# A change to a kernel

A Trainium2 kernel in Tile. Each change is traced through the code before it is run; then its result is given, and at the end why.

## The inputs

From the reference program:

~~~python
D_MODEL = 1024
BATCH = 1
SEQ = 256
DEPTH = 2
N_META = 16
CHUNK = 128
PAD = CHUNK - N_META
EPS = 1e-6
NEG_INF = -1e30
D_FF = 2816
FOX_HEADS = 8
FOX_DIM = 64
FOX_W = FOX_HEADS * FOX_DIM
GDN_HEADS = 4
GDN_DK = 128
GDN_DV = 128
GDN_CONV = 4
GDN_QKW = GDN_HEADS * GDN_DK
GDN_VW = GDN_HEADS * GDN_DV
GDN_QKV = 2 * GDN_QKW + GDN_VW
HYB_SIZES = (FOX_W, FOX_W, FOX_W, FOX_HEADS, GDN_QKV, GDN_HEADS, GDN_HEADS, GDN_VW)
HYB_IN = 3 * FOX_W + FOX_HEADS + GDN_QKV + 2 * GDN_HEADS + GDN_VW
MIX_W = FOX_W + GDN_VW
RWKV_HEAD = 64
RWKV_HEADS = D_MODEL // RWKV_HEAD
RWKV_DECAY_LORA = 64
RWKV_A_LORA = 64
RWKV_GATE_LORA = 160
RWKV_GN_EPS = 64e-5
_first_inputs = first_inputs
_narrow_inputs = first_inputs
ATTN_HEADS = 8
HEAD_DIM = 64
ATTN_W = ATTN_HEADS * 2 * HEAD_DIM
Q_BLOCK = 128
LRU_W = D_MODEL
LRU_BLOCKS = 8
LRU_BW = LRU_W // LRU_BLOCKS
LRU_C = 8.0
CONV_W = 4
N_BRANCH = 2
IN_COLS = 3 * ATTN_W + 2 * LRU_W + N_BRANCH * D_MODEL
PEER_HEADS = 8
N_KEYS = 128
def setup_inputs(seed=0):
    out = dict(first_inputs(seed))
    for name, value in second_inputs(seed + 1).items():
        if name != "x":
            out[name + "_2"] = value
    return out
def setup_inputs(seed=0):
    import zlib
    import numpy as np
    out = dict(_drawn_inputs(seed))
    spreads = {}
    factors = {'lambda_qk_2': 3.553,
     'subln_g_2': 29.877,
     'conv_b_2': 6.587,
     'gate_a_b_2': 23.674,
     'gate_x_b_2': 22.879}
    for name, (base, spread) in spreads.items():
        noise = np.random.default_rng([zlib.crc32(name.encode()), seed]).standard_normal(out[name].shape)
        drawn = base * np.exp(spread * noise) if base else spread * noise
        out[name] = __import__('jax').numpy.asarray(drawn.astype(out[name].dtype))
    for name, factor in factors.items():
        out[name] = (out[name] * factor).astype(out[name].dtype)
    return out
~~~

## The kernel

This version passes the check below. Parts that the changes do not touch are left out, as marked.

~~~python
import math
from contextlib import ExitStack, contextmanager
import numpy as np
import concourse.bass as bass
import concourse.tile as tile
from concourse import mybir
# ... lines 7 to 12 stand in the diff
AF = mybir.ActivationFunctionType
OP = mybir.AluOpType
AX = mybir.AxisListType
PSUM = bass.MemoryType.PSUM
P = 128
KT = 8
T1 = 272
NM = 16
# ... lines 21 to 28 left out
class Core:
    def __init__(self, tc, ctx, a):
# ... lines 31 to 33 left out
        self.wp = ctx.enter_context(tc.tile_pool(name="wp", bufs=2))
        self.xp = ctx.enter_context(tc.tile_pool(name="xp", bufs=2))
        self.tp = ctx.enter_context(tc.tile_pool(name="tp", bufs=3))
        self.ps = ctx.enter_context(tc.tile_pool(name="ps", bufs=4, space=PSUM))
        self.n, self.active, self.due, self.ahead = 0, [], [], []
# ... lines 39 to 47 left out
    def pmm(self, shape=(P, 512), tag="mm", bufs=3):
        return self.ps.tile(list(shape), F32, name=self.nm(tag), tag=tag, bufs=bufs)
    def wload(self, src, n, rows=P):
        nc = self.nc
        if self.ahead:
            return self.ahead.pop()
        w = self.wp.tile([P, n], F32, name=self.nm("w"), tag="w", bufs=WB)
        nc.sync.dma_start(w[:rows], src)
        hi, lo = [], []
        for s in range(0, n, 512):
            e = min(n, s + 512)
            wh = self.wp.tile([P, e - s], F32R, name=self.nm("wh"), tag="wh", bufs=4)[:rows]
            wl = self.wp.tile([P, e - s], F32R, name=self.nm("wl"), tag="wl", bufs=4)[:rows]
            self.at_s = nc.scalar.copy(wh, w[:rows, s:e])
            self.at_v = nc.vector.tensor_tensor(wl, w[:rows, s:e], wh, op=OP.subtract)
            hi.append(wh)
            lo.append(wl)
        return Halves(hi), Halves(lo)
# ... lines 66 to 78 left out
    def mm3(self, out, wh, wl, xh, xl, start, stop):
        mm = self.nc.tensor.matmul
        mm(out, wh, xh, start=start, stop=False)
        mm(out, wh, xl, start=False, stop=False)
        self.at_t = mm(out, wl, xh, start=False, stop=stop)
    def split(self, src, T, tag, bufs=2):
# ... lines 85 to 90 left out
    def rstd(self, h, T, n, eps, defer=lambda i, f: f()):
# ... lines 92 to 100 left out
        N = len(tiles)
# ... lines 102 to 112 left out
        def rows():
# ... lines 114 to 123 left out
        V = self.nc.vector
        i = r.bitcast(I32)
        V.tensor_scalar(i, m.bitcast(I32), 1, None, op0=OP.logical_shift_right)
        V.tensor_scalar(i, i, -1, 0x5F3759DF, op0=OP.mult, op1=OP.add)
        for _ in range(3):
# ... lines 129 to 131 left out
    def prep(self, h, g, T, eps=1e-6):
# ... lines 133 to 142 left out
    def cols(self, src, name, n=KT):
# ... lines 144 to 146 left out
    def ffn(self, h, g, w_in, w_out, T, lo=0):
        with ExitStack() as ctx:
            self._ffn(ctx, h, g, w_in, w_out, T, lo)
    def _ffn(self, ctx, h, g, w_in, w_out, T, lo):
# ... lines 151 to 153 left out
        N = T - lo
# ... lines 155 to 171 left out
        for j in range(22):
            ps = []
            for s in range(2):
                self.tick()
                wh, wl = self.wload(w_in[j, s], KT * P)
# ... lines 177 to 183 left out
        for m in range(KT):
            p = self.pmm()
            for q0, q1 in ((0, 8), (8, 15), (15, 22)):
                wh, wl = self.wload(w_out[m, :, q0 * P : q1 * P], (q1 - q0) * P)
# ... lines 188 to 192 left out
    K, M = w.shape
# ... lines 194 to 197 left out
    T, D = x.shape
# ... lines 199 to 253 left out
class Block1(Core):
# ... lines 255 to 278 left out
        nc.scalar.activation(e, e, AF.Exp, scale=-1.0)
# ... lines 280 to 291 left out
        nc, a, T = self.nc, self.a, T1
        with ExitStack() as ctx:
            self._hybrid(ctx, h, g)
    def _hybrid(self, ctx, h, g):
        nc, a, T = self.nc, self.a, T1
        hp = ctx.enter_context(self.tc.tile_pool(name=self.nm("hy"), bufs=1))
        V, S, G, M, TR = nc.vector, nc.scalar, nc.gpsimd, nc.tensor.matmul, nc.tensor.transpose
        nm, after, tick = self.nm, self.after, self.tick
        def ht(shape, name, dt=F32, tag=None, bufs=1):
            return hp.tile(list(shape), dt, name=nm(name), tag=tag or name, bufs=bufs)
        psm = lambda: self.pmm(tag="sm", bufs=4)
        ident, ones = self.ident, self.ones
        xh, xl, r = self.prep(h, g, T)
        mask = self.konst(hp, "mask", U8, 12)
# ... lines 306 to 320 left out
        og = self.cols_in(hp, a["hyb_o_gain"], 1)
        V.tensor_scalar(og, og, 0.5, None, op0=OP.mult)
# ... lines 323 to 327 left out
        def proj(j):
            tick()
            wh, wl = self.wload(a["hyb_w"][j], KT * P)
# ... lines 331 to 336 left out
        cols, lg = ht([P, 3, 12], "cols"), ht([P, 3, 12], "lg")
# ... lines 338 to 515 left out
        def gate(hd):
            p = proj(12 + hd)
            z = ht([P, T], "cy", bufs=2)
            V.tensor_tensor(z, p, r, op=OP.mult)
            th = ht([P, T], "cth", bufs=2)
            S.activation(th, z, AF.Tanh, scale=0.5)
            V.scalar_tensor_tensor(gz[:, hd], th, 1.0, z, op0=OP.add, op1=OP.mult)
# ... lines 523 to 534 left out
        oh, ol = [ht([P, 4, T], "ofh", F32R, tag="rawq")], [ht([P, 4, T], "ofl", F32R, tag="rawk")]
        def chunk(i):
            n = TILES[i][1]
            LT, N = lt[i], Ns[i]
            Tt, X = ht([P, 4, n], f"ivt{i}"), ht([P, 4, n], f"ivx{i}")
            yield from self.inverse(LT[:n], N[:n], Tt[:n], X[:n], mask, n, 4, int(math.log2(n)), psm)
        o_g = ht([P, 4, T], "og", tag="rawv")
        def recur():
            st = None
            for i, (t0, n) in enumerate(TILES):
# ... lines 545 to 577 left out
                if i < 2:
                    st = s2
# ... lines 580 to 605 left out
        def attend(j, i):
# ... lines 607 to 609 left out
            L = ht([P, 2, T], "L", bufs=3)
# ... lines 611 to 669 left out
        for m in range(KT):
            wh, wl = self.wload(a["hyb_w_out"][m], KT * P)
# ... lines 672 to 680 left out
    def inverse(self, LT, N, Tt, X, mask, n, H, levels, psm):
        nc = self.nc
        V, S, M = nc.vector, nc.scalar, nc.tensor.matmul
        ident = self.ident[:n, :n]
        v3 = lambda p: p[:n, : H * n].rearrange("p (a b) -> p a b", a=H)
        mk = lambda b, t=0: mask[:n, (7 * t + b) * P : (7 * t + b) * P + n].unsqueeze(1).to_broadcast([n, H, n])
        def flip(dst, src):
            p = psm()
            for q in range(H):
                nc.tensor.transpose(p[:n, q * n : (q + 1) * n], src[:, q], ident)
            S.copy(dst, v3(p))
        S.copy(N, ident.unsqueeze(1).to_broadcast([n, H, n]))
        V.copy_predicated(N, mk(0), LT)
        yield
        flip(Tt, N)
        yield
        for b in range(1, levels):
            p = psm()
            for q in range(H):
                M(p[:n, q * n : (q + 1) * n], LT[:, q], Tt[:, q], start=True, stop=True)
            S.copy(X, v3(p))
            yield
            p = psm()
            last = b == levels - 1
            for q in range(H):
                M(p[:n, q * n : (q + 1) * n], *((X[:, q], N[:, q]) if last else (N[:, q], X[:, q])), start=True, stop=True)
            if last:
                V.copy_predicated(N, mk(b), v3(p))
            else:
                V.copy_predicated(Tt, mk(b, 1), v3(p))
                yield
                flip(N, Tt)
                yield
    def base(self, LT, N, Tt, L, id64, mask, H):
        V, S = self.nc.vector, self.nc.scalar
# ... lines 716 to 741 stand in the diff
    def together(self, tasks, width, until=None, aside=None, once=False):
        active = self.active
        while tasks or active:
            while tasks and len(active) < width:
                active.append(tasks.pop(0))
            for t in list(active):
                if next(t, self) is self:
                    active.remove(t)
            if aside is not None and next(aside, self) is self:
                aside = None
            if once or until is not None and until not in active and until not in tasks:
                break
        for _ in aside or ():
            pass
    def weave(self, *parts):
        parts = [[g, n, 0] for g, n in zip(parts[::2], parts[1::2])]
        while parts:
            t = min(parts, key=lambda t: (t[2] + 0.5) / t[1])
            t[2] += 1
            if next(t[0], self) is self:
# ... lines 762 to 765 left out
    def _rwkv(self, ctx, h, g):
        nc, a, T = self.nc, self.a, T1
        V, S, G, M, TR = nc.vector, nc.scalar, nc.gpsimd, nc.tensor.matmul, nc.tensor.transpose
        nm = self.nm
        psm = lambda: self.pmm(tag="sm", bufs=4)
        op_ = ctx.enter_context(self.tc.tile_pool(name=nm("ro"), bufs=1))
        def mk(pool):
            def f(shape, name, dt=F32, tag=None, bufs=1):
                return pool.tile(list(shape), dt, name=nm(name), tag=tag or name, bufs=bufs)
            return f
        ot = mk(op_)
        NT = 256
# ... lines 778 to 790 left out
        BK = [ot([P, 4, P], f"BK{m}") for m in range(8)]
        AR = [ot([P, 4, P], f"AR{m}") for m in range(8)]
# ... lines 793 to 811 left out
        def project(name, m, x, n0):
            wh, wl = self.wload(a[name][m], KT * P)
# ... lines 814 to 817 left out
        with ExitStack() as c1:
# ... lines 819 to 845 left out
            def lora(name, n, x, lo=0):
                wh, wl = self.wload(a[name], KT * n)
# ... lines 848 to 964 left out
        with ExitStack() as c2_:
            p2 = c2_.enter_context(self.tc.tile_pool(name=nm("r2"), bufs=1))
            t2 = mk(p2)
            mask = self.konst(p2, "mask64", U8)
            gm = self.konst(p2, "gm")
            id64 = t2([P, 64], "id64")
            V.tensor_tensor(id64, ident[:, :64], ident[:, 64:], op=OP.add)
            halves = lambda t: t.rearrange("p (q r y) -> p r q y", r=2, y=64)
            four = lambda p: p[:, :256].rearrange("p (a b) -> p a b", a=4)
            def values():
                for m in range(KT):
                    wh, wl = self.wload(a["rwkv_w_v"][m], KT * P)
                    yield
                    p = self.pmm()
                    for k in range(KT):
                        self.mm3(p[:, :T], wh[:, k * P : (k + 1) * P], wl[:, k * P : (k + 1) * P], xv[0][k], xv[1][k], k == 0, k == KT - 1)
                        if k == 3:
                            yield
                    S.copy(vf[m], p[:, :T])
                    yield
            LK = t2([P, 16, 16], "LK0")[32:48]
            N0 = t2([P, 4, 64], "N0")
            def first():
                p = psm()
                for m in range(KT):
                    bcast(p[:, m * NM : (m + 1) * NM], rh[:, :NM], rl[:, :NM], m)
                x = c0[:, :, 0:3:2]
                V.tensor_tensor(x, x, p[:, :P].rearrange("p (m y) -> p m y", m=8).unsqueeze(2).to_broadcast([P, 8, 2, NM]), op=OP.mult)
                yield
                LT, Tt, X = (t2([P, 4, 64], f"{t}f") for t in ("LT", "Tt", "X"))
                for r_ in range(2):
                    b0 = 64 * r_
                    pl, pt, pk = psm(), psm(), psm()
                    V.memset(pl[:, :P], 0.0)
                    V.memset(pt[:, :P], 0.0)
                    for e in range(8):
                        q, j = 32 * (e % 4), e // 4
                        s = slice(j * 64 + q % 64, j * 64 + q % 64 + 16)
                        b_, k_, a_ = (c0[b0 : b0 + 64, e, x] for x in range(3))
                        M(pl[q : q + 16, s], b_, a_, start=True, stop=True)
                        M(pt[q : q + 16, s], a_, b_, start=True, stop=True)
                        M(pk[32:48, e * 16 : (e + 1) * 16], k_, a_, start=True, stop=True)
                    two = lambda t: t[:, 2 * r_ : 2 * r_ + 2].rearrange("p a b -> p (a b)")
                    S.copy(two(LT), pl[:, :P])
                    self.base(LT[:, 2 * r_ : 2 * r_ + 2], N0[:, 2 * r_ : 2 * r_ + 2], Tt[:, 2 * r_ : 2 * r_ + 2], pt[:, :P].rearrange("p (a b) -> p a b", a=2), id64, mask, 2)
# ... lines 1010 to 1017 stand in the diff
                        p = psm()
                        bcast(p[:, :T], rh, rl, m)
                        for t in (AR, BK):
                            x = inner(t[m])
# ... lines 1022 to 1027 stand in the diff
                for c in range(2):
                    ch = 2 * (i - 1) + c
                    ps = [psm() for _ in range(2)]
                    for q in range(4):
                        for r_ in range(2):
                            hs = slice(64 * r_, 64 * r_ + 64)
                            M(ps[r_][:, q * P : (q + 1) * P], BK[4 * g + q][hs, ch], AR[4 * g + q][hs, ch], start=True, stop=True)
                    x = t2([P, 8, P], f"G{c}", bufs=3)
                    for r_ in range(2):
                        V.tensor_tensor(x[:, 4 * r_ : 4 * r_ + 4], ps[r_].rearrange("p (a b) -> p a b", a=4), gm[:, (1 - c) * P : (2 - c) * P].unsqueeze(1).to_broadcast([P, 4, P]), op=OP.mult)
# ... lines 1038 to 1055 stand in the diff
            def start(g):
                UV, bk = t2([P, 512], f"UV0{g}"), t2([P, 4, P], f"bt{g}")
                U0, V0 = UV[:16], UV[32:48]
                G.memset(UV[:32], 0.0)
                G.memset(bk[:32], 0.0)
                p, p_ = psm(), psm()
                for q in range(4):
                    m, sl = 4 * g + q, slice(q * P, (q + 1) * P)
                    M(p[32:48, sl], vf[m][:, :NM], ident, start=True, stop=True)
# ... lines 1065 to 1067 left out
                for s in (slice(0, 16), slice(32, 48)):
                    V.tensor_copy(bk[s].rearrange("p a b -> p (a b)"), p_[s])
                yield
                Z0 = t2([P, 2, 64], f"Z0{g}")
# ... lines 1072 to 1078 left out
                ps = [psm() for _ in range(2)]
# ... lines 1080 to 1086 left out
                st = t2([P, 4, 64], "st", bufs=4)
                p = psm()
                for q in range(4):
                    for r_ in range(2):
                        M(p[64 * r_ : 64 * r_ + 64, q * 64 : (q + 1) * 64], bk[:48, q, 64 * r_ : 64 * r_ + 64], UV[:48, vc(q, r_)], start=True, stop=True)
                V.tensor_tensor(st, four(p), pc[:, 0, 4 * g : 4 * g + 4].unsqueeze(2).to_broadcast([P, 4, 64]), op=OP.mult)
                yield
                return st
            def chunks(g):
                st = yield from start(g)
                for i in (1, 2):
                    while (g, i) not in solved:
                        yield
                    N, gt = solved[g, i]
                    t0 = TILES[i][0]
                    UV = [t2([P, 8, 64], f"UV{c}{g}") for c in range(2)]
                    p = psm()
                    for q in range(4):
                        TR(p[:, q * P : (q + 1) * P], vf[4 * g + q][:, t0 : t0 + P], ident)
                    for c, cp in enumerate((S.copy, V.tensor_copy)):
# ... lines 1107 to 1117 stand in the diff
                        ch = 2 * (i - 1) + c
                        us, vs = us_[c], vs_[c]
                        ps = [psm() for _ in range(2)]
# ... lines 1121 to 1130 stand in the diff
                            for q in range(4):
                                TR(p[:, q * P : (q + 1) * P], BK[4 * g + q][:, ch], ident)
# ... lines 1133 to 1141 stand in the diff
                            p = psm()
                            for q in range(4):
                                for r_ in range(2):
                                    hs = slice(64 * r_, 64 * r_ + 64)
                                    M(p[hs, q * 64 : (q + 1) * 64], bt[:, q, hs], UV[c][:, 4 * r_ + q], start=True, stop=True)
                            s2 = t2([P, 4, 64], "st", bufs=4)
                            V.tensor_tensor(s2, four(p), st, op=OP.add)
                            V.tensor_tensor(s2, s2, pc[:, 1 + ch, 4 * g : 4 * g + 4].unsqueeze(2).to_broadcast([P, 4, 64]), op=OP.mult)
                            yield
                        ps = [psm() for _ in range(2)]
                        for r_ in range(2):
                            for q in range(4):
                                M(ps[r_][vs, q * 64 : (q + 1) * 64], gt[c][:, 4 * r_ + q, vs], UV[c][:, 4 * r_ + q], start=q == 0, stop=False, skip_group_check=True)
                        for q in range(4):
                            for r_ in range(2):
                                hs = slice(64 * r_, 64 * r_ + 64)
                                M(ps[r_][vs, q * 64 : (q + 1) * 64], AR[4 * g + q][hs, ch, vs], st[hs, q], start=False, stop=q == 3, skip_group_check=True)
                        for r_ in range(2):
                            (V.tensor_copy if r_ else S.copy)(halves(Y[vs])[:, r_], four(ps[r_][vs]))
                        if ch < 3:
                            st = s2
                        yield
                    freed[0] += 1
                    after.append(finish(g, i))
            oh, ol, gg = {}, {}, []
            def finish(g, i):
                sl, Y = slice((i - 1) * P, i * P), Ys[g, i]
                st, mv = t2([P, 8, 6], "gst", bufs=2), t2([P, 8, 2], "gmv", bufs=4)
                Y3 = Y.rearrange("p (a b) -> p a b", a=8)
                for s in range(8):
                    V.bn_stats(st[:, s], Y3[:, s])
                for s in range(8):
                    V.bn_aggr(mv[:, s], st[:, s])
                mean, rs = mv[:, :, 0], mv[:, :, 1]
                V.tensor_scalar(rs, rs, 64e-5, None, op0=OP.add)
                G.tensor_tensor(rs, rs, self.mhalf[:, :1].to_broadcast([P, 8]), op=OP.pow)
                V.tensor_tensor(Y3, Y3, mean.unsqueeze(2).to_broadcast([P, 8, 64]), op=OP.subtract)
# ... lines 1179 to 1182 left out
                vs = [vf[4 * g + q][:, NM:][:, sl] for q in range(4)]
                for q in range(4):
                    V.tensor_tensor(vs[q], vs[q], p[:, q * P : (q + 1) * P], op=OP.mult)
                V.tensor_tensor(Y3, Y3, rs.unsqueeze(2).to_broadcast([P, 8, 64]), op=OP.mult)
                yield
                p = psm()
                for q in range(4):
                    TR(p[:, q * P : (q + 1) * P], Y[:, q * P : (q + 1) * P], ident)
# ... lines 1191 to 1199 stand in the diff
                    V.scalar_tensor_tensor(t, t, col(LB, m), gg[m][:, sl], op0=OP.add, op1=OP.mult)
                    S.copy(oh[m][:, sl], t)
# ... lines 1202 to 1208 stand in the diff
                for m in range(8):
                    ms = slice(m * P, (m + 1) * P)
                    p = self.pmm()
                    self.mm3(p[:, :NT], g2[0][0][:, ms], g2[0][1][:, ms], gh[:, 0], gl[:, 0], True, False)
                    self.mm3(p[:, :NT], g2[1][0][:, ms], g2[1][1][:, ms], gh[:32, 1], gl[:32, 1], False, True)
                    t = self.xp.tile([P, T], F32, name=nm("gg"), tag=f"xh{m}", bufs=1)[:, :NT]
# ... lines 1215 to 1248 stand in the diff
    q = w_in
    small = np.concatenate([q[:, 1536:1544], q[:, 3080:3088]], 1)
    big = np.concatenate([q[:, 1544:3080], q[:, 3088:3600], q[:, 0:1536]], 1)
    return {
        "hyb_small": small.reshape(8, P, 16).transpose(1, 0, 2).reshape(P, 128),
        "hyb_w": blocks(big),
# ... lines 1255 to 1261 left out
def lay_rwkv(mu, w_r, w_k, w_v, w0, w1, w2, a0, a1, a2, g1, g2, k_k, k_a, r_k, ln_w, ln_b, w_o):
    vec = np.concatenate([colsof(v.reshape(-1)) for v in (a0, k_k, k_a, r_k, ln_w, ln_b)] + [colsof(mu[i]) for i in range(6)], 1)
    return {
# ... lines 1265 to 1273 left out
        "rwkv_w_k": blocks(w_k),
        "rwkv_w_r": blocks(w_r),
        "rwkv_w_v": blocks(w_v),
        "rwkv_w_o": blocks(w_o),
    }
# ... lines 1279 to 1284 stand in the diff
        self.c, self.x, self.g, self.b, self.eps = core, x, g, b, eps
        self.n = T2 + (2 if b is not None else 0)
        self.h, self.l, self.p = [], [], None
        self.st = core.tp.tile([P, 2, KT, 6], F32, name=core.nm("bst"), tag="sqa", bufs=1)
    def tiles(self, k):
        c = self.c
        return (c.xp.tile([P, T1], F32R, name=c.nm(t), tag=f"{t}{k}", bufs=1)[:, : self.n] for t in ("xh", "xl"))
    def add(self, k):
        nc, g = self.c.nc, self.g[:, k : k + 1]
        h, l = self.tiles(k)
        if self.b is not None:
            for n, v, f in ((0, self.g, 1.0), (1, self.b, self.scale)):
                e, v = slice(T2 + n, T2 + n + 1), v[:, k : k + 1]
                nc.scalar.activation(h[:, e], v, AF.Copy, scale=f)
                nc.vector.scalar_tensor_tensor(l[:, e], v, f, h[:, e], op0=OP.mult, op1=OP.subtract)
        nc.scalar.activation(h[:, :T2], self.x[k], AF.Copy, scale=g)
        nc.vector.scalar_tensor_tensor(l[:, :T2], self.x[k], g, h[:, :T2], op0=OP.mult, op1=OP.subtract)
        self.h.append(h)
        self.l.append(l)
    def stats(self, k):
        c = self.c
        if k % 2 == 0:
            self.p = c.pmm(tag="sm", bufs=4)
        for i in range(2):
            t = self.p[:, (2 * (k % 2) + i) * P : (2 * (k % 2) + i + 1) * P]
            c.nc.tensor.transpose(t, self.x[k][:, i * P : (i + 1) * P], c.ident)
            c.nc.vector.bn_stats(self.st[:, i, k], t)
    def rows(self):
# ... lines 1313 to 1337 left out
    def product(self, src, acc):
        c = self.c
        c.tick()
        wh, wl = c.wload(src, KT * P)
        p = c.pmm(tag="acc", bufs=1) if acc else c.pmm()
        for k in range(KT):
            s = slice(k * P, (k + 1) * P)
            c.mm3(p[:, : self.n], wh[:, s], wl[:, s], self.h[k], self.l[k], k == 0, k == KT - 1)
        return p[:, : self.n]
# ... lines 1347 to 1355 left out
        return nc.scalar.activation(t, t, f, scale=self.scale, bias=w[:, 1:2])
    def normed(self, k):
# ... lines 1358 to 1378 left out
    def lead(self, srcs, use, then, first=KT - 1):
        c, n = self.c, len(srcs)
        ps = []
# ... lines 1382 to 1401 left out
class Block2(Block1):
# ... lines 1403 to 1408 left out
    def _mixer(self, ctx, x, norm, l, lam_init):
        nc, a, T = self.nc, self.a, T2
        V, S, G, M, TR = nc.vector, nc.scalar, nc.gpsimd, nc.tensor.matmul, nc.tensor.transpose
        nm = self.nm
        mp = ctx.enter_context(self.tc.tile_pool(name=nm("mx"), bufs=1))
        def ht(shape, name, dt=F32, bufs=1):
            return mp.tile(list(shape), dt, name=nm(name), tag=name, bufs=bufs)
        psm = lambda: self.pmm(tag="sm", bufs=4)
        ident = self.ident
        gt = ht([P, 16, T], "gt")
# ... lines 1419 to 1429 left out
        after, tick, due = self.after, self.tick, self.due
        def block(name, j, yh, yl):
            tick()
            wh, wl = self.wload(a[name][j], KT * P)
# ... lines 1434 to 1477 left out
        st = ht([P, 8, T], "st")
# ... lines 1479 to 1524 left out
        def values(j):
            tick()
            w = [self.wload(a[f"m{l}_w_v"][j][:, f * 1024 : (f + 1) * 1024], 1024) for f in range(2)]
            p = self.pmm()
            for i in range(2):
                ts = slice(i * P, (i + 1) * P)
                for q in range(KT):
                    ws = slice(q % 4 * T, (q % 4 + 1) * T)
                    self.mm3(p[:, i * T : (i + 1) * T], xh[q][:, ts], xl[q][:, ts], w[q // 4][0][:, ws], w[q // 4][1][:, ws], q == 0, q == KT - 1)
            vt = ht([P, 2, T], "vt", bufs=2)
            S.copy(vt.rearrange("p a b -> p (a b)"), p)
            tick()
            return vt
# ... lines 1538 to 1566 left out
        def head(hd, vt):
# ... lines 1568 to 1571 left out
            def logits(i):
                nk = (i + 1) * P
                mx, sm = ht([P, 2], "mxx", bufs=2), ht([P, 2], "sm", bufs=2)
                L = ht([P, 2, T], "L", bufs=2)
# ... lines 1576 to 1589 left out
            def flip(i, L):
                p = psm()
                for i2 in range(i + 1):
                    TR(p[:, i2 * P : (i2 + 1) * P], L[:, 0, i2 * P : (i2 + 1) * P], ident)
                A = ht([P, 2, P], "pt", bufs=2)
                S.copy(A[:, : i + 1].rearrange("p a b -> p (a b)"), p[:, : (i + 1) * P])
                after(1, lambda: outs(i, A))
            def outs(i, A):
                p = psm()
                for i2 in range(i + 1):
                    M(p[:, :P], vt[:, i2, vs], A[:, i2], start=i2 == 0, stop=i2 == i)
                V.tensor_copy(ya[hd][:, i * P : (i + 1) * P], p[:, :P])
                if i:
                    sq = ht([P, T], "sq")
                    S.activation(sq, ya[hd], AF.Square)
                    after(1, lambda: norms(hd, sq))
# ... lines 1606 to 1608 left out
        def gate(q):
            last[0] = S.activation(gt[:, q], proj(40 + q), AF.Tanh, scale=0.5)
# ... lines 1611 to 1655 left out
    def _peer(self, ctx, x, norm, l, out):
        nc, a, T = self.nc, self.a, T2
        V, S, G, M, TR = nc.vector, nc.scalar, nc.gpsimd, nc.tensor.matmul, nc.tensor.transpose
        nm = self.nm
        pp = ctx.enter_context(self.tc.tile_pool(name=nm("pe"), bufs=1))
        def ht(shape, name, dt=F32, bufs=1):
            return pp.tile(list(shape), dt, name=nm(name), tag=name, bufs=bufs)
        psm = lambda: self.pmm(tag="sm", bufs=4)
        ident = self.ident
        act = ht([P, NB, T], "act")
        H = NB // 2
        def carve(c, shape, dt=F32):
# ... lines 1668 to 1694 left out
        def step():
            i = next(steps, -1)
            if i >= 0:
                while len(gens) <= i:
                    gens.append(topk(len(gens)))
                with self.behind():
                    next(gens[i])
        v16 = [carve(c, [16, 16]) for c in (75, 102)]
        x16 = [carve(c, [16, 16], U32) for c in (76, 103)]
        def query(j):
            self.tick()
            wh, wl = self.wload(a[f"p{l}_wq"][j], 1024)
            p = self.pmm()
            for k in range(KT):
                self.mm3(p[:, :T], wh[:, k * P : (k + 1) * P], wl[:, k * P : (k + 1) * P], xh[k], xl[k], k == 0, k == KT - 1)
            S.copy(qs(j), p[:, :T])
            self.after(1, lambda: scores(j, qs(j)))
            step()
        def top16(src, vals, idx):
            V.max(vals[:, :8], src)
            V.max_index(idx[:, :8], vals[:, :8], src)
# ... lines 1716 to 1722 stand in the diff
            t16, c16, d1 = carve(b0 + 4, [8, 16]), carve(b0 + 5, [8, 16], U32), carve(b0 + 6, [8, 15])
            xf, mx = carve(b0 + 7, [16, 16]), carve(b0 + 8, [8])
            cf, bf, ef = (carve(b0 + 8, [4, 8, 16])[:, n] for n in range(1, 4))
            ge, pr, p15 = carve(85, [8, 16, 15]), carve(93, [8, 16, 16]), carve(93, [8, 16, 15])
            pairs = [slice(q, q + 2) for q in range(0, 8, 2)]
            bc = lambda t, n: t.unsqueeze(2).to_broadcast([P, 8, n])
            sl = slice(i * P, (i + 1) * P)
            def flip(t):
                p = psm()
                TR(p[:, :P], t.rearrange("p a b -> p (a b)"), ident)
                return p[:, :P]
# ... lines 1734 to 1738 left out
            for a0, a1 in ((0, 1), (1, 2), (2, 3), (3, 4), (4, 5), (5, 8), (8, 16)):
# ... lines 1740 to 1742 left out
                V.tensor_tensor(cv, va[:, :, a0:a1].unsqueeze(3).to_broadcast(shp), vb[:, :, :nb].unsqueeze(2).to_broadcast(shp), op=OP.add)
                s += na * nb
            yield
            for hd in range(8):
                top16(cand[:, hd], t16[:, hd], c16[:, hd])
                if hd % 2:
                    yield
            V.tensor_copy(mx, t16[:, :, 0])
            V.tensor_tensor(t16, t16, bc(mx, 16), op=OP.subtract)
# ... lines 1752 to 1758 left out
            for n, hs in enumerate(pairs):
                V.tensor_tensor(ge[:, hs], cf[:, hs].unsqueeze(3).to_broadcast(shp), stt.unsqueeze(1).unsqueeze(1).to_broadcast(shp), op=OP.is_ge)
                V.tensor_tensor(p15[:, hs], ge[:, hs], ln.unsqueeze(1).unsqueeze(1).to_broadcast(shp), op=OP.mult)
                V.tensor_tensor(ge[:, hs], ge[:, hs], d1[:, hs].unsqueeze(2).to_broadcast(shp), op=OP.mult)
                if n % 2:
                    yield
            for n, hs in enumerate(pairs):
                V.tensor_reduce(bf[:, hs], p15[:, hs], axis=AX.X, op=OP.add)
                if n % 2:
                    yield
            V.tensor_tensor(bf, cf, bf, op=OP.subtract)
            shp = [P, 2, 16, 16]
            for n, hs in enumerate(pairs):
                V.tensor_tensor(pr[:, hs], bf[:, hs].unsqueeze(3).to_broadcast(shp), kc[:, :16].unsqueeze(1).unsqueeze(1).to_broadcast(shp), op=OP.is_equal)
                V.tensor_tensor(pr[:, hs], pr[:, hs], xb[:, hs].unsqueeze(2).to_broadcast(shp), op=OP.mult)
                if n % 2:
                    yield
            for n, hs in enumerate(pairs):
                V.tensor_reduce(ef[:, hs], ge[:, hs], axis=AX.X, op=OP.add)
                if n % 2:
                    yield
            V.tensor_tensor(ef, ef, xa[:, :, 0:1].to_broadcast([P, 8, 16]), op=OP.add)
            V.tensor_reduce(mx, t16, axis=AX.X, op=OP.add)
            V.reciprocal(mx, mx)
            V.tensor_tensor(t16, t16, bc(mx, 16), op=OP.mult)
            yield
            for n, hs in enumerate(pairs):
                V.tensor_reduce(cf[:, hs], pr[:, hs], axis=AX.X, op=OP.add)
                if n % 2:
# ... lines 1788 to 1804 stand in the diff
            o = COFF["iota"][0]
            nc.sync.dma_start(kc, a["consts"][:, o : o + P + 32])
            V.tensor_copy(iota2, kc[:, :P].unsqueeze(2).to_broadcast([P, P, 2]))
        self.after(4, numbers)
        def units(c):
            self.tick()
            wh, wl = self.wload(a[f"p{l}_u"][c], 1024)
            p = self.pmm()
            for k in range(KT):
                self.mm3(p[:, :T], wh[:, k * P : (k + 1) * P], wl[:, k * P : (k + 1) * P], xh[k], xl[k], k == 0, k == KT - 1)
            S.activation(act[:, c], p[:, :T], AF.Gelu_apprx_tanh)
# ... lines 1816 to 1842 stand in the diff
            def before(c):
                for n in due(c):
                    made.append((n, marks(f, n)))
            def after(c):
                for n, m in made:
                    rest.append((c, n, spread(*m)))
                made.clear()
                while rest and (rest[0][0] <= c - 2 or c >= 62):
                    _, n, p = rest.pop(0)
# ... lines 1852 to 1854 left out
        def outs(c):
            wh, wl = self.wload(a[f"p{l}_v"][c], 1024)
            ah = self.xp.tile([P, T], F32R, name=nm("ah"), tag=f"xh{4 + c % 4}", bufs=1)
            al = self.xp.tile([P, T], F32R, name=nm("al"), tag=f"xl{4 + c % 4}", bufs=1)
            S.copy(ah, act[:, c])
            V.tensor_tensor(al, act[:, c], ah, op=OP.subtract)
            return (wh, ah), (wh, al), (wl, ah)
        def add(c, m, parts):
            i, f = m // 4, m // 2 % 2
            for n, (w_, a_) in enumerate(parts):
                flags = dict(start=c == 0 and n == 0 and m % 2 == 0, stop=c == NB - 1 and n == 2, skip_group_check=True)
                if out is None:
                    M(po[m // 2][:, m % 2 * T : m % 2 * T + T], w_[:, m * P : (m + 1) * P], a_, **flags)
                elif m % 2 == 0:
                    M(po[m // 2], a_[:, i * P : (i + 1) * P], w_[:, f * 512 : f * 512 + 512], **flags)
        if out is not None:
            xt, gb = carve(0, [2, 1024]), carve(8, [2, 1024])
        def turn(m):
# ... lines 1873 to 1880 left out
        def last():
            parts = [outs(c) for c in (NB - 2, NB - 1)]
            mv = [carve(17 + 2 * i, [2]) for i in range(2)]
            for i in range(2):
                st = carve(16 + 2 * i, [2, 6])
# ... lines 1886 to 1908 left out
        before, after = weighing(0)
# ... lines 1910 to 1913 left out
        before, after = weighing(1)
# ... lines 1915 to 1954 left out
def body(tc, a, out):
    with ExitStack() as ctx:
# ... lines 1957 to 1960 left out
        with ExitStack() as c1:
            hp = c1.enter_context(tc.tile_pool(name="h", bufs=1))
# ... lines 1963 to 2009 left out
~~~

## The check

Each version is built for the chip and then run in the instruction-level simulator with its race detector on. The run must end, and the outputs must be finite and agree with the reference within bounds. A version can fail by a data race, a semaphore race, a deadlock, NaN or inf, wrong values, a read of memory that it has not written, or a refusal by the build. The simulator fills memory that was never written with NaN and refuses most reads of bytes that still belong to an earlier tile. Tile gives a tile its slot at its first write; tiles of one tag take their slots in the order in which the code first writes them, while other ready work may be reordered; a deadlock over slots is found when the kernel is built.

## Change 1, to the kernel above

~~~diff
--- before.py
+++ after.py
@@ -7,6 +7,7 @@
 F32 = mybir.dt.float32
 F32R = mybir.dt.float32r
 BF16 = mybir.dt.bfloat16
+F16 = mybir.dt.float16
 U32 = mybir.dt.uint32
 I32 = mybir.dt.int32
 U8 = mybir.dt.uint8
@@ -716,26 +717,31 @@
         for t, m, src in ((N, 0, LT), (Tt, 6, L)):
             S.copy(t, id64.unsqueeze(1).to_broadcast([P, H, 64]))
             V.copy_predicated(t, mask[:, m * 64 : (m + 1) * 64].unsqueeze(1).to_broadcast([P, H, 64]), src)
-    def doubled(self, LT, N, Tt, X, mask, H, levels, psm):
+    def doubled(self, LT, N, Tt, X, mask, H, levels, psm, cross=False):
         V, S, M = self.nc.vector, self.nc.scalar, self.nc.tensor.matmul
-        v3 = lambda p: p[:, : H * 64].rearrange("p (a b) -> p a b", a=H)
-        mk = lambda n: mask[:, n * 64 : (n + 1) * 64].unsqueeze(1).to_broadcast([P, H, 64])
-        def product(A, B):
-            p = psm()
-            for q in range(H):
-                for s in (slice(0, 64), slice(64, 128)):
-                    M(p[s, q * 64 : (q + 1) * 64], A[s, q], B[s, q], start=True, stop=True)
-            return v3(p)
+        two = (slice(0, 64), slice(64, 128))
+        def product(dst, A, B, rows, cols, use):
+            n = H // 2 if cross and rows != cols else H
+            ps = [psm() for _ in range(0, H, n)]
+            for q in range(n):
+                for s in range(2):
+                    for f, p in enumerate(ps):
+                        t = cross and q + f * n >= H // 2
+                        k, o = two[s ^ (t and rows)], two[s ^ (t and cols)]
+                        M(p[o, q * 64 : (q + 1) * 64], A[k, q + f * n], B[k, q + f * n], start=True, stop=True)
+            for f, p in enumerate(ps):
+                use(dst[:, f * n : (f + 1) * n], p[:, : n * 64].rearrange("p (a b) -> p a b", a=n))
+        mk = lambda n, h: mask[:, n * 64 : (n + 1) * 64].unsqueeze(1).to_broadcast([P, h, 64])
+        new = lambda n: lambda d, p: later.append((d, mk(n, d.shape[1]), p))
         for b in range(1, levels):
-            S.copy(X, product(LT, Tt))
+            later = []
+            product(X, LT, Tt, False, True, S.copy)
             yield
             if b < levels - 1:
-                t = product(N, X)
-                n = product(X, N)
-                V.copy_predicated(Tt, mk(6 + b), t)
-            else:
-                n = product(X, N)
-            V.copy_predicated(N, mk(b), n)
+                product(Tt, N, X, True, False, new(6 + b))
+            product(N, X, N, True, True, new(b))
+            for t in later:
+                V.copy_predicated(*t)
             yield
     def round(self, tasks):
         return [t for t in tasks if next(t, self) is not self]
@@ -1010,8 +1016,9 @@
                     V.tensor_tensor(LK[:, 8 * r_ : 8 * r_ + 8], pk[32:48, :128].rearrange("p (a b) -> p a b", a=8), gm[32:48, 32:48].unsqueeze(1).to_broadcast([16, 8, 16]), op=OP.mult)
                     yield
                 yield from self.doubled(LT, N0, Tt, X, mask, 4, 4, psm)
-            solved, turn, freed = {}, [0], [0]
+            solved, turn, freed, normed = {}, [0], [0], []
             us_, vs_ = (slice(64, 128), slice(0, 64)), (slice(0, 64), slice(64, 128))
+            ns_ = (us_, vs_)
             def unit(g, i):
                 if i == 1:
                     for m in range(4 * g, 4 * g + 4):
@@ -1022,6 +1029,9 @@
                             V.tensor_tensor(x, x, c4(p[:, NM:T]), op=OP.mult)
                         if m % 2:
                             yield
+                    normed.append(g)
+                while g not in normed:
+                    yield
                 z = turn[0] = (turn[0] + 1) % 2
                 LT, Tt, X = (t2([P, 8, 64], f"{t}{z}") for t in ("LT", "Tt", "X"))
                 N, gt = t2([P, 8, 64], "N", bufs=3), []
@@ -1038,18 +1048,21 @@
                     S.copy(LT[us_[c]], x[us_[c], :, us_[c]])
                     gt.append(x)
                     yield
-                ps = [psm() for _ in range(2)]
+                ps = [psm() for _ in range(3)]
                 for q in range(4):
                     for c in range(2):
                         ch = 2 * (i - 1) + c
                         for r_ in range(2):
                             hs = slice(64 * r_, 64 * r_ + 64)
-                            M(ps[r_][us_[c], q * 64 : (q + 1) * 64], AR[4 * g + q][hs, ch, us_[c]], BK[4 * g + q][hs, ch, us_[c]], start=True, stop=True)
+                            a_, b_ = (t[4 * g + q][hs, ch, us_[c]] for t in (AR, BK))
+                            M(ps[r_][us_[c], q * 64 : (q + 1) * 64], a_, b_, start=True, stop=True)
+                            if r_:
+                                M(ps[2][vs_[c], q * 64 : (q + 1) * 64], b_, a_, start=True, stop=True)
                 for r_ in range(2):
                     h4 = slice(4 * r_, 4 * r_ + 4)
-                    self.base(LT[:, h4], N[:, h4], Tt[:, h4], four(ps[r_]), id64, mask, 4)
+                    self.base((LT[:, h4], four(ps[2]))[r_], N[:, h4], Tt[:, h4], four(ps[r_]), id64, mask, 4)
                 yield
-                yield from self.doubled(LT, N, Tt, X, mask, 8, 6, psm)
+                yield from self.doubled(LT, N, Tt, X, mask, 8, 6, psm, True)
                 solved[g, i] = N, gt
             Ys, after = {}, []
             vc = lambda q, r_: slice(q * P + 64 * r_, q * P + 64 * r_ + 64)
@@ -1107,11 +1120,13 @@
                         cp(UV[c][vs_[c]].rearrange("p (r q) y -> p r q y", r=2), halves(p[vs_[c]]))
                     yield
                     Z = t2([P, 8, 64], f"Z{g}")
-                    p = psm()
-                    for s in range(8):
+                    ps = [psm() for _ in range(2)]
+                    for q in range(4):
                         for c in range(2):
-                            M(p[us_[c], s * 64 : (s + 1) * 64], gt[c][vs_[c], s, us_[c]], UV[c][vs_[c], s], start=True, stop=True)
-                    S.copy(Z.rearrange("p a b -> p (a b)"), p)
+                            for r_ in range(2):
+                                M(ps[r_][ns_[r_][c], q * 64 : (q + 1) * 64], gt[c][vs_[c], 4 * r_ + q, us_[c]], UV[c][vs_[c], 4 * r_ + q], start=True, stop=True)
+                    for r_ in range(2):
+                        (V.tensor_copy if r_ else S.copy)(Z[:, 4 * r_ : 4 * r_ + 4], four(ps[r_]))
                     yield
                     Y = Ys[g, i] = t2([P, 512], f"Y{g}", bufs=2)
                     for c in range(2):
@@ -1121,10 +1136,10 @@
                         for q in range(4):
                             for r_ in range(2):
                                 hs = slice(64 * r_, 64 * r_ + 64)
-                                M(ps[r_][us, q * 64 : (q + 1) * 64], AR[4 * g + q][hs, ch, us], st[hs, q], start=True, stop=True)
+                                M(ps[r_][ns_[r_][c], q * 64 : (q + 1) * 64], AR[4 * g + q][hs, ch, us], st[hs, q], start=True, stop=True)
                         for r_ in range(2):
-                            z = Z[us, 4 * r_ : 4 * r_ + 4]
-                            V.tensor_tensor(z, four(ps[r_][us]), z, op=OP.add)
+                            z = Z[ns_[r_][c], 4 * r_ : 4 * r_ + 4]
+                            V.tensor_tensor(z, four(ps[r_][ns_[r_][c]]), z, op=OP.add)
                         if ch < 3:
                             bt = t2([P, 4, P], f"bt{g}")
                             p = psm()
@@ -1133,9 +1148,10 @@
                             S.copy(bt.rearrange("p a b -> p (a b)"), p)
                         yield
                         ps = [psm() for _ in range(2)]
+                        for q in range(4):
+                            for r_ in range(2):
+                                M(ps[r_][us, q * 64 : (q + 1) * 64], N[ns_[r_][c], 4 * r_ + q], Z[ns_[r_][c], 4 * r_ + q], start=True, stop=True)
                         for r_ in range(2):
-                            for q in range(4):
-                                M(ps[r_][us, q * 64 : (q + 1) * 64], N[us, 4 * r_ + q], Z[us, 4 * r_ + q], start=True, stop=True)
                             (S.copy if r_ else V.tensor_copy)(UV[c][us, 4 * r_ : 4 * r_ + 4], four(ps[r_][us]))
                         yield
                         if ch < 3:
@@ -1191,9 +1207,7 @@
                 for q in range(4):
                     m = 4 * g + q
                     if i == 1:
-                        if q % 2 == 0:
-                            x = t2([P, 2, NT], ("Tt0", "Tt1", "X0", "X1")[m // 2] + "o", F32R, ("Tt0", "Tt1", "X0", "X1")[m // 2])
-                        oh[m] = x[:, q % 2]
+                        oh[m] = t2([P, NT], f"oh{m}", F32R)
                         ol[m] = self.xp.tile([P, T], F32R, name=nm("ol"), tag=f"xl{m}", bufs=1)[:, :NT]
                     t = self.tp.tile([P, P], F32, name=nm("t"), tag="dg", bufs=2)
                     V.scalar_tensor_tensor(t, p[:, q * P : (q + 1) * P], col(LW, m), vs[q], op0=OP.mult, op1=OP.add)
@@ -1202,7 +1216,20 @@
                     V.tensor_tensor(ol[m][:, sl], t, oh[m][:, sl], op=OP.subtract)
                     if q == 1:
                         yield
+                ready.append((g, i))
                 yield
+            ready = []
+            def outs(g):
+                while (g, 1) not in ready or (g, 2) not in ready:
+                    yield
+                for m in range(KT):
+                    wh, wl = self.wload(a["rwkv_w_o"][m][:, g * 512 : g * 512 + 512], 512)
+                    p = self.pmm()
+                    for k in range(4):
+                        ks = slice(k * P, (k + 1) * P)
+                        self.mm3(p[:, :NT], wh[:, ks], wl[:, ks], oh[4 * g + k], ol[4 * g + k], k == 0, k == 3)
+                    V.tensor_tensor(h[m][:, NM:], p[:, :NT], h[m][:, NM:], op=OP.add)
+                    yield
             def gate():
                 g2 = [self.wload(a["rwkv_g2a"], 1024), self.wload(a["rwkv_g2b"], 1024, 32)]
                 yield
@@ -1215,34 +1242,34 @@
                     S.copy(t, p[:, :NT])
                     gg.append(t)
                     yield
-            val = values()
+            def filling():
+                for n, _ in enumerate(values()):
+                    valued[0] = n // 3
+                    yield
+                valued[0] = 8
+                yield from gate()
+                yield from outs(0)
+            valued = [0]
+            fill = filling()
             for _ in range(6):
-                next(val)
-            waiting = [(0, 1), (1, 1), (0, 2), (1, 2)]
-            active, chains, begun = [first()], [], 0
-            todo, later = [0, 1], []
-            fill = [val]
-            while fill or active or waiting or chains or todo or after:
+                next(fill)
+            waiting = [(0, 1), (0, 2), (1, 1), (1, 2)]
+            active, chains, begun, todo = [first()], [], 0, [0, 1]
+            while active or waiting or chains or todo or after:
                 while waiting and begun - len(solved) < 2 and begun - freed[0] < 3:
                     active.append(unit(*waiting.pop(0)))
                     begun += 1
                 active = self.round(active)
+                while todo and (todo[0], 1) in solved and valued[0] >= 4 * todo[0] + 4:
+                    chains.append(chunks(todo.pop(0)))
+                chains = self.round(chains)
+                if len(gg) == 8:
+                    after[:] = self.round(after)
                 for _ in range(2):
-                    fill = self.round(fill)
-                if not fill and not gg:
-                    fill = [gate()]
-                if val not in fill:
-                    while todo and (todo[0], 1) in solved:
-                        chains.append(chunks(todo.pop(0)))
-                    chains = self.round(chains)
-                if not active and not waiting and not fill:
-                    after[:] = self.round(after)
-            for m in range(KT):
-                wh, wl = self.wload(a["rwkv_w_o"][m], KT * P)
-                p = self.pmm()
-                for k in range(KT):
-                    self.mm3(p[:, :NT], wh[:, k * P : (k + 1) * P], wl[:, k * P : (k + 1) * P], oh[k], ol[k], k == 0, k == KT - 1)
-                V.tensor_tensor(h[m][:, NM:], p[:, :NT], h[m][:, NM:], op=OP.add)
+                    next(fill, None)
+            for g_ in (fill, outs(1)):
+                for _ in g_:
+                    pass
 def blocks(w):
     return wblocks(w).reshape(w.shape[1] // P, P, w.shape[0])
 def lay_hyb(w_in, fox_bf, conv, a_log, dt_bias, o_gain, w_out):
@@ -1279,6 +1306,7 @@
 T2 = 256
 ALPHA = (2.0 * 2) ** 0.25
 NB = 128
+GS = 2.0**14
 class Norm:
     def __init__(self, core, x, g, b, eps, scale=1.0):
         self.scale = scale
@@ -1716,7 +1744,7 @@
             V.match_replace(src, vals[:, :8], src, -3e38)
             V.max(vals[:, 8:], src)
             V.max_index(idx[:, 8:], vals[:, 8:], src)
-        i1T, i2T, gp = ht([P, T], "i1T", BF16), ht([P, T], "i2T", BF16), ht([P, T // 8, 3, 8], "gp", BF16)
+        i1T, i2T, gp = ht([P, T], "i1T", F16), ht([P, T], "i2T", F16), ht([P, T // 8, 2, 8], "gp", F16)
         def topk(i):
             b0 = (75, 102)[i]
             cand = carve(b0 + 2, [8, 50])
@@ -1788,17 +1816,13 @@
                     yield
             S.copy(i1T[:, sl], flip(ef))
             S.copy(i2T[:, sl], flip(cf))
-            p = flip(t16)
-            g = xf.rearrange("p a b -> p (a b)")[:, :P]
-            by8 = lambda t: t.rearrange("p (a b) -> p a b", b=8)
+            p = flip(t16).rearrange("p (a b) -> p a b", b=8)
             gq = lambda n: gp[:, i * 16 : i * 16 + 16, n]
-            S.copy(gq(0), by8(p))
-            V.tensor_tensor(by8(g), by8(p), gq(0), op=OP.subtract)
-            S.copy(gq(1), by8(g))
-            V.tensor_tensor(gq(2), by8(g), gq(1), op=OP.subtract)
+            S.activation(gq(0), p, AF.Copy, scale=GS)
+            V.scalar_tensor_tensor(gq(1), p, GS, gq(0), op0=OP.mult, op1=OP.subtract)
             yield
         xh, xl = norm.lead([a[f"p{l}_wq"][j] for j in range(LEAD)], led, a[f"p{l}_wq"][LEAD])
-        iota2 = ht([P, P, 2], "iota2", BF16)
+        iota2 = ht([P, P, 2], "iota2", F16)
         kc = carve(101, [P + 32])
         stt, ln = kc[:, P : P + 15], kc[:, P + 15 : P + 30]
         def numbers():
@@ -1816,27 +1840,27 @@
         def marks(f, n):
             ts = slice(8 * n, 8 * n + 8)
             two = lambda t: t.rearrange("p (a b) -> p a b", b=2)
-            o2 = ht([P, 4, P, 2], "o2", BF16, 2)
+            o2 = ht([P, 4, P, 2], "o2", F16, 2)
             V.tensor_tensor(o2, iota2.unsqueeze(1).to_broadcast([P, 4, P, 2]), two(i2T[:, ts]).unsqueeze(2).to_broadcast([P, 4, P, 2]), op=OP.is_equal)
-            o1 = ht([P, 4, H, 2], "o1", BF16, 2)
+            o1 = ht([P, 4, H, 2], "o1", F16, 2)
             V.tensor_tensor(o1, iota2[:, f * H : (f + 1) * H].unsqueeze(1).to_broadcast([P, 4, H, 2]), two(i1T[:, ts]).unsqueeze(2).to_broadcast([P, 4, H, 2]), op=OP.is_equal)
-            og = ht([P, 12, H, 2], "og", BF16, 2)
+            og = ht([P, 8, H, 2], "og", F16, 2)
             V.tensor_tensor(
-                og.rearrange("p (s a) c b -> p s a c b", s=3),
-                o1.unsqueeze(1).to_broadcast([P, 3, 4, H, 2]),
-                gp[:, n].rearrange("p s (a b) -> p s a b", b=2).unsqueeze(3).to_broadcast([P, 3, 4, H, 2]),
+                og.rearrange("p (s a) c b -> p s a c b", s=2),
+                o1.unsqueeze(1).to_broadcast([P, 2, 4, H, 2]),
+                gp[:, n].rearrange("p s (a b) -> p s a b", b=2).unsqueeze(3).to_broadcast([P, 2, 4, H, 2]),
                 op=OP.mult,
             )
             return o2, og
         def spread(o2, og):
             p = psm()
             for t in range(8):
-                for s in range(3):
-                    M(p[:, t * H : (t + 1) * H], o2[:, t // 2, :, t % 2], og[:, 4 * s + t // 2, :, t % 2], start=t == 0 and s == 0, stop=s == 2, skip_group_check=True)
+                for s in range(2):
+                    M(p[:, t * H : (t + 1) * H], o2[:, t // 2, :, t % 2], og[:, 4 * s + t // 2, :, t % 2], start=t == 0 and s == 0, stop=s == 1, skip_group_check=True)
             return p
         def apply(f, n, p):
             av = act[:, f * H : (f + 1) * H, 8 * n : 8 * n + 8]
-            V.tensor_tensor(av, p.rearrange("p (t c) -> p c t", t=8), av, op=OP.mult)
+            V.scalar_tensor_tensor(av, p.rearrange("p (t c) -> p c t", t=8), 1.0 / GS, av, op0=OP.mult, op1=OP.mult)
         def weighing(f):
             due = lambda c: range(32 * c // 60, min(32, 32 * (c + 1) // 60))
             made, rest = [], []
~~~

### Trace

1. The hunks, in the diff's order.
 - `F16` alias.
 - `doubled`: `product` gets `dst`, `rows`, `cols`, `use`; up to three `sm` banks are live; predicated copies are deferred in `later`.
 - `normed`, `ns_`: bookkeeping; `unit` waits on `normed`.
 - `unit`: a third bank `ps[2]`; `base` takes PSUM as `LT` for r_=1.
 - `chunks`: Z in two banks, with the r_=1 halves swapped; N and Z read at `ns_`.
 - `finish`: `oh{m}` becomes its own tag; `ready`. `outs(g)` splits the output projection by group.
 - Driver: `filling`, `valued`, new unit order, earlier `finish`.
 - Peer: `gp`, `i1T`, `i2T`, `iota2`, `o1`, `o2`, `og` become F16, two terms instead of three, scale `GS`.

2. Layout in `doubled(..., 8, 6, psm, True)`. For heads 4..7, LT (`x[us_[c], :, us_[c]]`) and Tt lie at `us_[c]`, and N must lie at `vs_[c]`. For X: rows False, cols True, so `k = two[s]`, `o = two[s ^ True]`: operands unswapped, X swapped. For Tt: rows True, cols False: N and X are read swapped and the output lands unswapped. For N: both True: reads swapped, writes swapped. Each head keeps both matmul operands on one half and each result lands where its destination lives. With `cross` False, `t` is False, `s ^ False` is s, and n = H: the old form for `first`. The indices are right.

3. Do two row tiles meet in one bank and quadrant? The Trainium skill's PSUM page says that unsynchronized TensorE writes from different row tiles of one tiling mode there collide. In X, n=4 gives two banks: f=0 has rows 0→out 0 and 64→64; f=1 has 0→64 and 64→0. Each half of each bank has one row tile. Tt mirrors that, and N uses one bank with o = k throughout. In Z, `ps[0]` maps rows `vs_` to `us_`, and `ps[1]` maps `vs_` to `vs_`. The `AR`/`st` product uses row tile r_ alone in bank r_. In `N[ns_[r_][c]]` times Z, each bank sees one c and one row tile. `ps[2]` is written only under `if r_`, so only from rows 64..127. No shared quadrant.

4. PSUM slots, `sm` bufs=4. In a middle trip, b=2: two banks for X, both copied by `S.copy` before the yield; then two for Tt and one for N, read by `V.copy_predicated(*t)` with nothing allocated between. Three live tiles fit four slots. `unit` likewise holds three until the `base` calls. `finish` keeps `p` over `if q == 1: yield`, and runs beside chains. If three finishes hold p and a chunk wants two more banks, is there a cycle? The remaining reads, `V.scalar_tensor_tensor(t, p[:, q * P ...` for q=2,3, need `vs`, `gg`, `dg`, `oh`, `ol`, none of which waits on a later `sm` tile. They are ready work and may go ahead of the blocked matmul, so the slot frees.

5. Values of the new N start. Matmul is lhsT.T @ rhs: `M(ps[2][vs_[c] ...], b_, a_)` gives b^T a, the same product as `BK`, `AR` into x. It lacks the `gm` factor, but the L handed to `base` for Tt also comes raw and goes through a mask. `copy_predicated` takes only masked entries; `mask` spans 128 partitions and is applied to both chunks alike, each chunk on a different half. One PSUM data input with an SBUF mask was already the form used for L. Could `gm` carry a sign? N from the gm-scaled LT and Tt from raw L must already agree in the old solver, and `first` uses raw `pl` for both. Consistent.

6. Hazard inside a trip: N is read by both products and written only in the loop over `later`, after all matmuls are issued. Tile orders reads before those writes. `later` is assigned before any `new` callback runs.

7. Z: `Z[:, 4 * r_ : 4 * r_ + 4]` copies all 128 partitions of 256 columns. `ns_[r_][0]` and `ns_[r_][1]` cover both halves, so nothing unwritten is read. The later add uses the same `ns_` on both operands.

8. Driver, first trips. Units (0,1) and (0,2) start; (0,2) yields until `normed.append(g)`, reached after two yields, and follows in the same round, so z is 1 then 0, separate LT/Tt/X tags. Both need about 15 yields. `first` needs 1+2+6=9 and is done before `chunks(0)` reads N0. Unit (1,1) starts next with z=1; (1,2) needs begun − freed < 3, so one chunk step must end, which also frees the N and G slots (bufs=3). `chunks(0)` depends only on (0,1), (0,2) and `valued`, never on (1,2), so the loop advances.

9. `valued`: yield index n=3m+2 follows `S.copy(vf[m]`. At n=12, `valued` is 4 and vf[0..3] exist; 8 is set only after the generator ends, so `start(1)` reads written vf. `gate` follows; `finish` waits on `len(gg) == 8`. `outs(0)` yields until both finishes have appended; by the final loop `after` is empty, so `outs(1)` ends too.

10. Could unit (1,1) read something that `gate` has overwritten? Its scaling now comes around round 17, while `gate` ends around round 14. `gate` writes weight slots, `mm` banks and `xh{m}`. The unit reads `rh`, `rl`, AR and BK. AR and BK are in `op_`; where `rh` and `rl` are allocated is left out, so this stays an unclosed possibility.

11. `outs`: layout `blocks` puts k in columns, so columns g*512+k*128 meet `oh[4 * g + k]`. `ol` takes `xl{m}` after the values phase, as before. Summing two groups into h gives the same total. `wload` with 512 yields one wh and one wl, used before the yield. `gate` holds four of each, but `fill` is sequential.

12. Space: `oh{m}` adds 8 x 256 x 4 = 8 KiB in p2, against a former reuse of Tt and X. The pools' other contents are partly left out, so no total can be formed. This remains a risk of refusal.

13. F16: weights are at most 1, scaled to 16384, below the fp16 limit. The residual leaves about 22 bits; 0..127 and 0/1 are exact. `og` is [P, 8, H, 2], indexed `4 * s + t // 2` up to 7, with s stopping at 1. `stop=s == 1` matches `range(2)`. `gq(1)` has one PSUM input. `apply` divides by GS exactly once. ScalarE and VectorE write F16 only into SBUF. Legal and accurate.

14. Weighing: no printed line produces a fault. The riskiest new access is the read of N at `ns_[r_][c]` with swapped halves; `k, o = two[s ^ (t and rows)], two[s ^ (t and cols)]` together with `ps[2][vs_[c]...]` closes it. Remaining doubts are the 8 KiB of `oh` and the home of `rh`. The forecast is that the version passes.

Verdict before the run: it passes the check (chance of passing: 79 in 100).

### Result

The version passed the check. It also gave the right result on a Trainium2 chip.

## Why change 1 passed

A near version produced NaN or inf:

~~~text
NonfiniteError: sm_2843_13513 has 1 nan elements, 0.0030517578125%
~~~

From that version to this one:

~~~diff
--- before.py
+++ after.py
@@ -1017,5 +1017,5 @@
                     yield
                 yield from self.doubled(LT, N0, Tt, X, mask, 4, 4, psm)
-            solved, turn, freed = {}, [0], [0]
+            solved, turn, freed, normed = {}, [0], [0], []
             us_, vs_ = (slice(64, 128), slice(0, 64)), (slice(0, 64), slice(64, 128))
             ns_ = (us_, vs_)
@@ -1030,4 +1030,7 @@
                         if m % 2:
                             yield
+                    normed.append(g)
+                while g not in normed:
+                    yield
                 z = turn[0] = (turn[0] + 1) % 2
                 LT, Tt, X = (t2([P, 8, 64], f"{t}{z}") for t in ("LT", "Tt", "X"))
~~~

The easiest break was the new unit order `(0, 1), (0, 2)`. Only a unit with `i == 1` rescales AR and BK, in place, for all its group's chunks (`c4(p[:, NM:T])`), yielding after each two values of m. Both units enter `active` before the first round. The rule: a read traced before the in-place multiply takes the old value, and Tile's ordering preserves that.

Without the guard, round 1 scales m=0 and m=1 and yields. Unit (0, 2) then runs its c=0 product over q=0..3, so q=2 and q=3 use unscaled operands. Its `x` feeds LT and `gt`. In round 3 the start of the inverse reads the now scaled AR and BK, so the parts also disagree.

`normed.append(g)` after the m loop, with `while g not in normed`, holds (0, 2) until round 3. Of the two differing hunks, the first only creates the list `normed` and the second adds exactly these lines.

The message names one NaN in an `sm` tile; 0.0030517578125% is 1 in 32768, the size of a 128 by 256 view. It names no instruction; likely the badly scaled factors overflowed in the repeated products of `doubled` or in the chunk products after them.

The trace in hindsight. The forecast was right. Step 8 decided it: it follows both units to `normed.append(g)` and has (0, 2) proceed in the same round. It does not say what the wait prevents, and step 14 ranks the swapped halves as riskiest instead. One detail of step 5 is false: `first` does not use raw `pl` for both, since its N starts from `pl` (copied to LT) and its Tt from `pt`; both are raw, so the conclusion drawn there stands. Recounts hold: about 15 yields per unit, 9 for `first`, three live `sm` banks, 8 KiB for `oh`. Step 5 rested partly on presumed agreement with the old solver; steps 10 and 12 on left-out allocations. The result settles for this build that the space fits, that the slots of step 4 make no deadlock, and that `rh` and `rl` were intact when group 1 read them.

To carry over. When generator tasks are reordered so that one task's in-place rescaling serves its siblings, count the yields and check that each sibling waits until the whole rescaling has been traced before its first read.
